# A change to a kernel

A Trainium2 kernel in Tile. Each change is traced through the code before it is run; then its result is given, and at the end why.

## The inputs

From the reference program:

~~~python
D_MODEL = 1024
BATCH = 1
SEQ = 512
DEPTH = 2
DEC_BATCH = 1
DEC_SEQ = 32
PAST_LEN = 1024
CHUNK = 64
Q_BLOCK = 128
GMLP_CHUNK = 128
D_A = D_MODEL // 4
N_A_HEADS = 4
A_HEAD = D_A // N_A_HEADS
D_B = D_MODEL // 2
N_B_HEADS = 8
V_DIM = D_B // N_B_HEADS
NOPE_DIM = 64
ROPE_DIM = 32
Q_LORA = 384
KV_LORA = 256
ROPE_THETA = 10000.0
ATTN_SCALE = (NOPE_DIM + ROPE_DIM) ** -0.5
D_C = D_MODEL // 4
N_C_BLOCKS = 4
C_HEAD = D_C // N_C_BLOCKS
LRU_CONV = 4
LRU_C = 8.0
D_MIX = D_A + D_B + D_C
IN_SPLITS = (D_A, D_A, Q_LORA, KV_LORA, ROPE_DIM, D_C, D_C)
D_IN = sum(IN_SPLITS)
D_FF = 2816
FFN_CONV = 3
ALPHA = (2.0 * DEPTH) ** 0.25
BETA = (8.0 * DEPTH) ** -0.25
LN_EPS = 1e-5
RMS_EPS = 1e-6
kernel_name = "hymba_style_gmlp_mla_rglru_streaming_step"
~~~

The reference program's inputs, by name, type and shape:

~~~text
x_prompt: float32 [1, 512, 1024]
x_sample: float32 [1, 32, 1024]
cache_kv_latent: float32 [2, 1, 1024, 256]
cache_k_rope: float32 [2, 1, 1024, 32]
state_lru_h: float32 [2, 1, 256]
state_lru_conv: float32 [2, 1, 3, 256]
state_ffn_conv: float32 [2, 1, 2, 5632]
ln1_g: float32 [2, 1024]
ln1_b: float32 [2, 1024]
ln2_g: float32 [2, 1024]
ln2_b: float32 [2, 1024]
w_in: float32 [2, 1024, 1696]
w_o: float32 [2, 1024, 1024]
gmlp_w_s: float32 [2, 4, 128, 128]
gmlp_b_s: float32 [2, 4, 128]
mla_q_norm_g: float32 [2, 384]
mla_w_uq: float32 [2, 384, 768]
mla_kv_norm_g: float32 [2, 256]
mla_w_uk: float32 [2, 256, 8, 64]
mla_w_uv: float32 [2, 256, 8, 64]
lru_conv_w: float32 [2, 4, 256]
lru_conv_b: float32 [2, 256]
lru_w_r: float32 [2, 4, 64, 64]
lru_b_r: float32 [2, 256]
lru_w_i: float32 [2, 4, 64, 64]
lru_b_i: float32 [2, 256]
lru_lam: float32 [2, 256]
ffn_w_up: float32 [2, 1024, 5632]
ffn_conv_w: float32 [2, 3, 5632]
ffn_conv_b: float32 [2, 5632]
ffn_w_down: float32 [2, 2816, 1024]
~~~

## The kernel

This version passes the check below. Parts that the changes do not touch are left out, as marked.

~~~python
from contextlib import ExitStack
import concourse.bass as bass
import concourse.tile as tile
from concourse import mybir
from concourse._compat import with_exitstack
F32 = mybir.dt.float32
F32R = mybir.dt.float32r
BF16 = mybir.dt.bfloat16
AF = mybir.ActivationFunctionType
ALU = mybir.AluOpType
AX = mybir.AxisListType
DEPTH = 2
D = 1024
SEQ = 512
DEC = 32
PAST = 1024
W = 548
HW = 274
S0 = 516
PG = 552
D_FF = 2816
# ... lines 22 to 25 left out
SCALE = 96 ** -0.5
# ... lines 27 to 33 left out
C_BS = 59
NVA = 63
C_NG1 = 63
C_NG2 = 71
F_W = 0
F_B = 132
F_ST = 176
NVF = 264
@with_exitstack
def trunk_kernel(ctx: ExitStack, tc: tile.TileContext, i, o, k):
    nc = tc.nc
# ... lines 45 to 51 stand in the diff
        return psum.tile([128, 512], F32, tag=tag, name=name, bufs={"ps": 5, "ss": 3}[tag])
    def const(shape, dt, name, bufs=1):
        return pool.tile(shape, dt, tag=name, name=name, bufs=bufs)
    def act(out, in_, func=AF.Copy, **kw):
        nc.scalar.activation(out=out, in_=in_, func=func, **kw)
    def tt(out, a, b, op, e=None):
        (e or nc.vector).tensor_tensor(out=out, in0=a, in1=b, op=op)
    def stt(out, a, s, b, op0, op1):
        nc.vector.scalar_tensor_tensor(out=out, in0=a, scalar=s, in1=b, op0=op0, op1=op1)
    def tsc(out, a, s1, s2, op0, op1=None, e=None):
        if op1 is None:
            (e or nc.vector).tensor_scalar(out=out, in0=a, scalar1=s1, scalar2=None, op0=op0)
        else:
            (e or nc.vector).tensor_scalar(out=out, in0=a, scalar1=s1, scalar2=s2, op0=op0, op1=op1)
    def split(hi, lo, src):
        act(hi, src)
        tt(lo, src, hi.bitcast(F32), ALU.subtract)
    def mm3(ps, lh, ll, rh, rl, start, stop):
        nc.tensor.matmul(ps, lh, rh, start=start, stop=False)
        nc.tensor.matmul(ps, lh, rl, start=False, stop=False)
        nc.tensor.matmul(ps, ll, rh, start=False, stop=stop)
    def load_w(src, kk, cols, name):
        wr = pool.tile([128, kk, cols], F32, tag="wr", name=name + "r", bufs=BUFS["wr"])
        nc.sync.dma_start(out=wr, in_=src)
        return wr
    def split_w(wr, kk, cols, name):
        wh = pool.tile([128, kk, cols], F32R, tag="wh", name=name + "h", bufs=BUFS["wh"])
        wl = pool.tile([128, kk, cols], F32R, tag="wl", name=name + "l", bufs=BUFS["wl"])
        split(wh, wl, wr)
        return wh, wl
    def weights(src, kk, cols, name):
        return split_w(load_w(src, kk, cols, name), kk, cols, name)
# ... lines 84 to 90 left out
    trim = const([128, 128], F32, "trim")
    nc.sync.dma_start(out=trim, in_=k["tri"])
    ropeq = const([128, 2, W], F32, "ropeq")
    nc.sync.dma_start(out=ropeq, in_=k["ropeq"])
    ropek = const([128, 2, 5, 32], F32, "ropek")
    nc.sync.dma_start(out=ropek, in_=k["ropek"])
    ones = const([128, 128], F32, "ones")
    nc.vector.memset(ones, 1.0)
    mrow = const([1, 128], BF16, "mrow")
    nc.vector.memset(mrow[:, 0:64], 1.0)
# ... lines 101 to 110 stand in the diff
    X = [[const([128, W], F32R, f"x{s}{m}") for m in range(8)] for s in ("h", "l")]
    XH, XL = X
    xd = [dram.tile([8, 128, W], F32, tag=f"xd{l}", name=f"xd{l}") for l in range(DEPTH)]
    def vec_stage(l):
        va = const([128, NVA + 16], F32, "va", 2)
        vf = const([128, NVF], F32, "vf", 1)
        kvg = const([128, 256], F32, "kvg", 1)
        nc.sync.dma_start(out=kvg, in_=i["mla_kv_norm_g"][l].rearrange("(o d) -> o d", o=1).to_broadcast([128, 256]))
        st = page("vst", tag="pp")
        ra = st[0:NVA, 0:128]
        r0 = 0
# ... lines 122 to 126 left out
        for nm in ("ln1_g", "ln1_b", "ln2_g", "ln2_b", "mla_q_norm_g"):
            put(i[nm][l].rearrange("(r p) -> r p", p=128))
        put(i["lru_conv_w"][l].rearrange("j (r p) -> (j r) p", p=128))
        for nm in ("lru_conv_b", "lru_b_r", "lru_b_i", "lru_lam"):
# ... lines 131 to 140 left out
        sp = const([128, 12], F32, "sp", 2)
# ... lines 142 to 147 left out
        nc.vector.reciprocal(out=sp[:, 6:8], in_=sp[:, 6:8])
# ... lines 149 to 157 left out
        st2 = page("vst2", tag="pp")
# ... lines 159 to 207 left out
    HV = (slice(0, HW), slice(HW, W))
    def col_weights(src, kk, name, kper=8):
        res = []
        for c in range(0, kk, kper):
            n = min(kper, kk - c)
            wh, wl = weights(src[128 * c:128 * (c + n)].rearrange("(k p) c -> p k c", p=128), n, 128, name)
            for j in range(n):
                res.append((wh, wl, j))
        return res
    def mms(ws, kts, hv, hook=None):
        bs = [bank("mm") for _ in ws]
        nk = len(kts)
        for j in range(nk):
            for b, w in zip(bs, ws):
                wh, wl, ci = w[j]
                rh, rl = kts[j]
                mm3(b[:, 0:HW], wh[:, ci, :], wl[:, ci, :], rh[:, HV[hv]], rl[:, HV[hv]], j == 0, j == nk - 1)
            if hook is not None and j == 2:
                hook()
        return [b[:, 0:HW] for b in bs]
# ... lines 228 to 236 stand in the diff
        sqs = [[page(f"sq{m}", tag="kb") for m in range(3)] for _ in range(2)]
        oc = const([128, 16], F32, "oc")
        def ev_xc(m, hv, ps):
            if hv == 0:
                act(xcb[m][:, 3:3 + HW], ps)
            else:
                act(xcb[m][:, 3 + HW:515], ps[:, 0:512 - HW])
                act(xcb[m][:, 518:550], ps[:, S0 - HW:HW])
        def ev_cq(m, hv, ps):
# ... lines 246 to 252 stand in the diff
        va, vf, kvg, sp4 = vecs[l] = vec_stage(l)
        for m in (1, 2):
            w = col_weights(win[:, 512 + 128 * m:640 + 128 * m], 8, f"wcq{m}")
            for hv in range(2):
# ... lines 257 to 263 stand in the diff
                nc.gpsimd.tensor_copy(out=x[:, 515 + j:516 + j], in_=va[:, C_CST + 2 * j + m:C_CST + 2 * j + m + 1])
            xc = page("xc", tag="pt")
            nc.gpsimd.memset(xc[:, 547:548], 0.0)
# ... lines 267 to 279 stand in the diff
            sq = [p[:, 0:HW] for p in sqs[hv]]
# ... lines 281 to 331 stand in the diff
            nc.vector.reciprocal(out=wq, in_=wq)
            act(r, r, AF.Sqrt, scale=4.0)
            tt(ig, ig, wq, ALU.mult)
            tt(ig, ig, r, ALU.mult)
            tsc(wq, wq, 2.0, -1.0, ALU.mult, ALU.add)
            hh = page("lh", tag="pt")
            nc.vector.tensor_tensor_scan(out=hh[:, 0:512], data0=wq[:, 0:512], data1=ig[:, 0:512], initial=0.0,
                                         op0=ALU.mult, op1=ALU.add)
# ... lines 340 to 346 left out
            tt(co[:, S0:W], hh[:, 515:547], co[:, S0:W], ALU.mult)
            cos_.append(co)
        for t in range(5):
            cs, n = tok(t)
            b = bank("kv")
            for j in range(8):
                wh, wl, ci = wkv[j]
                nc.tensor.matmul(b[0:n, 0:288], XH[j][:, cs], wh[:, ci, :], start=j == 0, stop=False)
# ... lines 355 to 363 stand in the diff
            act(junk[0:n, 0:256], b[0:n, 0:256], AF.Square, accum_out=sm[0:n, 0:1])
            tsc(sm[0:n, 1:2], sm[0:n, 0:1], 1.0 / 256, RMS_EPS, ALU.mult, ALU.add)
            rsqrt(sm[0:n, 2:3], sm[0:n, 1:2], sm[0:n, 3:4])
            stt(lat[0:n], b[0:n, 0:256], sm[0:n, 2:3], kvg[0:n], ALU.mult, ALU.mult)
            kr = krp[:, 96 * t:96 * t + 96]
            rt = const([128, 32], F32, "krt", 2)
            cosk, sink = ropek[0:n, 0, t, :], ropek[0:n, 1, t, :]
            nc.gpsimd.memset(kr[0:n, 0:64], 0.0)
            tt(kr[0:n, 64:96], b[0:n, 256:288], cosk, ALU.mult)
            tt(rt[0:n, 0:16], b[0:n, 272:288], sink[:, 0:16], ALU.mult)
            tt(rt[0:n, 16:32], b[0:n, 256:272], sink[:, 16:32], ALU.mult)
            tt(kr[0:n, 64:96], kr[0:n, 64:96], rt[0:n], ALU.add)
            if t < 4:
                nc.sync.dma_start(out=o[2][l, 0, 128 * t:128 * t + 128], in_=lat)
                nc.sync.dma_start(out=o[3][l, 0, 128 * t:128 * t + 128], in_=kr[:, 64:96])
            else:
# ... lines 380 to 387 stand in the diff
                for t in range(4):
                    transpose(b[:, 128 * t:128 * t + 128], lts[t][:, 128 * c:128 * c + 128])
                split(ckh[c][:, 0:512], ckl[c][:, 0:512], b)
# ... lines 391 to 482 stand in the diff
            gs = slice(128 * (pr % 2), 128 * (pr % 2) + 128)
            for hv in range(2):
# ... lines 485 to 543 stand in the diff
                for t in range(4):
                    c0 = 256 * (t % 2) + 128 * c
                    transpose(b[:, 128 * t:128 * t + 128], ga[t // 2][:, c0:c0 + 128])
                transpose(b2[:, 32 * c:32 * c + 32], ga[2][0:DEC, 128 * c:128 * c + 128])
                split(XH[c][:, 0:512], XL[c][:, 0:512], b)
                split(XH[c][:, S0:W], XL[c][:, S0:W], b2[:, 32 * c:32 * c + 32])
            b = bank("ocT")
            transpose(b[0:16, 0:128], oc)
            ocT = const([16, 128], F32, "ocT")
            act(ocT, b[0:16, 0:128])
            nc.sync.dma_start(out=o[4][l, 0].rearrange("(r p) -> r p", p=128), in_=ocT[0:2])
# ... lines 555 to 672 stand in the diff
            nc.vector.tensor_reduce(out=s[:, 3:4], in_=s[:, 0:3], axis=AX.X, op=ALU.max, negate=True)
            act(sp[g][0][:, 0:512], sp[g][0][:, 0:512], AF.Exp, bias=s[:, 3:4], accum_out=s[:, 5:6])
            act(sp[g][1][:, 0:544], sp[g][1][:, 0:544], AF.Exp, bias=s[:, 3:4], accum_out=s[:, 6:7])
            tt(s[:, 7:8], s[:, 5:6], s[:, 6:7], ALU.add)
# ... lines 677 to 721 stand in the diff
                split(XH[2 + pr][rs, S0:W], XL[2 + pr][rs, S0:W], b[rs, 64 * pr + 32 * j:64 * pr + 32 * j + 32])
    class LN:
        def __init__(self, xT, first_op, va, cg, cb, cng, spill, final):
            self.x, self.op, self.va, self.cg, self.cb, self.cng = xT, first_op, va, cg, cb, cng
            self.st = [None, None]
            self.spill = spill
            self.final = final
        def evac(self, m, hv, ps):
# ... lines 730 to 778 left out
        def stats(self, hv):
# ... lines 780 to 784 left out
            mu, v, rs, t = s, q, c, page("lnt", tag="kb")[:, 0:HW]
# ... lines 786 to 791 left out
        def apply(self, hv):
            va = self.va
            mu, rs, _ = self.st[hv]
# ... lines 795 to 812 left out
    def proj_ln(wsrc, kts, ln, name, kper, ns, pre):
# ... lines 814 to 821 left out
        for hv in range(2):
            ps = mms([w], kts, hv)[0]
# ... lines 824 to 834 left out
        for j in range(ns):
            ps = mms([ws[j]], kts, 1)[0]
# ... lines 837 to 840 left out
        def hook():
# ... lines 842 to 844 left out
    def wo_stage(l, va, pre):
# ... lines 846 to 855 left out
        nxt, hook = proj_ln(lambda m: i["w_o"][l, :, 128 * m:128 * m + 128], kts, ln, "wo", 8, 3, pre)
        return xT, nxt, hook
    def up_w(l, i_, s):
        c0 = D_FF * s + 128 * i_
        return col_weights(i["ffn_w_up"][l][:, c0:c0 + 128], 8, "wup", 8)
    def ffn(l, va, vf, xT, first, hook, pre):
# ... lines 862 to 865 left out
        for bl in range(NB):
# ... lines 867 to 898 left out
            if bl == 0:
                done = len(first)
                for hv in range(2):
                    ps = mms(first, KX, hv, hook if hv == 0 else None)
# ... lines 903 to 942 left out
        win = i["w_in"][l]
        return [col_weights(win[:, c:c + 128], 8, f"win{c}") for c in (1184, 1312, 512)]
    vecs = {}
    nxt, hook = [], None
# ... lines 947 to 949 left out
        va, vf, kvg, sp4 = vecs[l]
        xT, nxt, hook = wo_stage(l, va, lambda: [up_w(l, 0, 0), up_w(l, 0, 1), up_w(l, 1, 0)])
        nxt, hook = ffn(l, va, vf, xT, nxt, hook, (lambda: pre_in(l + 1)) if l + 1 < DEPTH else None)
# ... lines 953 to 977 left out
    ropeq = np.stack([np.tile(cos2.T, (4, 1)), np.tile(sin2.T, (4, 1))], 1) * f(SCALE)
    ropek = np.zeros((128, 2, 5, 32), f)
    for t in range(5):
        p0, n = (128 * t, 128) if t < 4 else (S0, DEC)
# ... lines 982 to 984 left out
    return dict(ident=np.eye(128, dtype=f), tri=tri, ropeq=np.ascontiguousarray(ropeq, f), ropek=ropek)
def kernel(**inputs):
# ... lines 987 to 1000 left out
    for n, shape in enumerate(_OUTS):
        outs.append(nc.dram_tensor(f"out_{n}_dram", shape, F32, kind="ExternalOutput").ap())
# ... lines 1003 to 1006 left out
~~~

## The check

Each version is built for the chip and then run in the instruction-level simulator with its race detector on. The run must end, and the outputs must be finite and agree with the reference within bounds. A version can fail by a data race, a semaphore race, a deadlock, NaN or inf, wrong values, a read of memory that it has not written, or a refusal by the build. The simulator fills memory that was never written with NaN and refuses most reads of bytes that still belong to an earlier tile. Tile gives a tile its slot at its first write; tiles of one tag take their slots in the order in which the code first writes them, while other ready work may be reordered; a deadlock over slots is found when the kernel is built.

## Change 1, to the kernel above

~~~diff
--- before.py
+++ after.py
@@ -45,7 +45,7 @@
     pool = ctx.enter_context(tc.tile_pool(name="sb", bufs=1))
     psum = ctx.enter_context(tc.tile_pool(name="ps", bufs=1, space=bass.MemoryType.PSUM))
     dram = ctx.enter_context(tc.tile_pool(name="dr", bufs=1, space=bass.MemoryType.DRAM))
-    BUFS = dict(pg=28, pt=12, kb=8, pp=6, wr=3, wh=5, wl=5)
+    BUFS = dict(pg=28, pt=12, kb=8, pp=6, cr=2, wr=2, wh=5, wl=5)
     def page(name, dt=F32, tag="pg"):
         return pool.tile([128, PG], dt, tag=tag, name=name, bufs=BUFS[tag])
     def bank(name, tag="ps"):
@@ -101,10 +101,9 @@
     nc.vector.memset(mrow[:, 64:128], 0.0)
     mcol = const([1, 64], BF16, "mcol")
     nc.vector.memset(mcol, -1e30)
-    QS = [const([128, 4, 64], F32R, f"QS{j}") for j in range(2)]
-    QR = [const([32, 8, 32], F32R, f"QR{j}") for j in range(2)]
-    for j in range(2):
-        nc.vector.memset(QS[j].bitcast(F32), 0.0)
+    QS = const([128, 4, 64], F32, "QS")
+    QR = const([32, 8, 32], F32, "QR")
+    nc.vector.memset(QS, 0.0)
     def transpose(out, in_):
         p = in_.shape[0]
         nc.tensor.transpose(out, in_, ident[0:p, 0:p])
@@ -228,9 +227,10 @@
     KX = [(XH[m], XL[m]) for m in range(8)]
     def tok(t):
         return (slice(128 * t, 128 * t + 128), 128) if t < 4 else (slice(S0, W), DEC)
+    def mm1(ps, a, b, start=True, stop=True):
+        nc.tensor.matmul(ps, a, b, start=start, stop=stop)
     def mixer(l, pre, hook):
         win = i["w_in"][l]
-        wx = pre
         xcb = [page(f"xcb{m}") for m in range(2)]
         gate = [page(f"gate{m}") for m in range(2)]
         cq = [page(f"cq{m}") for m in range(3)]
@@ -246,7 +246,7 @@
             act(cq[m][:, HV[hv]], ps)
             act(sqs[hv][m][:, 0:HW], ps, AF.Square)
         for hv in range(2):
-            ps = mms(wx, KX, hv, hook if hv == 0 else None)
+            ps = mms(pre, KX, hv, hook if hv == 0 else None)
             ev_xc(0, hv, ps[0])
             ev_xc(1, hv, ps[1])
             ev_cq(0, hv, ps[2])
@@ -257,7 +257,7 @@
                 ev_cq(m, hv, mms([w], KX, hv)[0])
         lru = []
         nc.vector.memset(oc, 0.0)
-        for m in range(2):
+        def lru_conv(m):
             x = xcb[m]
             nc.gpsimd.memset(x[:, 0:3], 0.0)
             for j in range(3):
@@ -267,13 +267,10 @@
             act(xc[:, 0:547], x[:, 0:547], AF.Identity, scale=va[:, C_CW + m:C_CW + m + 1], bias=va[:, C_CB + m:C_CB + m + 1])
             for j in range(1, 4):
                 stt(xc[:, 0:547], x[:, j:j + 547], va[:, C_CW + 2 * j + m:C_CW + 2 * j + m + 1], xc[:, 0:547], ALU.mult, ALU.add)
-            xh, xl = page("xch", F32R, "pt"), page("xcl", F32R, "pt")
-            split(xh[:, 0:W], xl[:, 0:W], xc[:, 0:W])
-            lru.append((xc, xh, xl))
-        for m in range(2):
-            w = col_weights(win[:, 1440 + 128 * m:1568 + 128 * m], 8, f"wga{m}")
-            for hv in range(2):
-                act(gate[m][:, HV[hv]], mms([w], KX, hv)[0], AF.Gelu_apprx_tanh)
+            for j in range(3):
+                nc.gpsimd.tensor_copy(out=oc[:, 4 + 2 * j + m:5 + 2 * j + m], in_=x[:, 512 + j:513 + j])
+                nc.gpsimd.tensor_copy(out=oc[:, 10 + 2 * j + m:11 + 2 * j + m], in_=x[:, 547 + j:548 + j])
+            lru.append(xc)
         cqh = [page(f"cqh{m}", F32R) for m in range(3)]
         cql = [page(f"cql{m}", F32R) for m in range(3)]
         def rms_a(hv):
@@ -281,51 +278,42 @@
             tt(sq[0], sq[0], sq[1], ALU.add)
             tt(sq[0], sq[0], sq[2], ALU.add)
             b = bank("rms")
-            nc.tensor.matmul(b[:, 0:HW], ones, sq[0], start=True, stop=True)
+            mm1(b[:, 0:HW], ones, sq[0])
             tsc(sq[1], b[:, 0:HW], 1.0 / 384, RMS_EPS, ALU.mult, ALU.add)
             rsqrt(sq[0], sq[1], sq[2])
             for m in range(3):
                 stt(cq[m][:, HV[hv]], cq[m][:, HV[hv]], va[:, C_QG + m:C_QG + m + 1], sq[0], ALU.mult, ALU.mult)
                 split(cqh[m][:, HV[hv]], cql[m][:, HV[hv]], cq[m][:, HV[hv]])
-        rms_a(0)
-        rms_a(1)
         wkv = []
         for c, n in ((0, 3), (3, 3), (6, 2)):
             wh, wl = weights(win[128 * c:128 * (c + n), 896:1184].rearrange("(k p) c -> p k c", p=128), n, 288, f"wkv{c}")
             wkv += [(wh, wl, j) for j in range(n)]
         ckh = [page(f"ckh{c}", F32R) for c in range(2)]
         ckl = [page(f"ckl{c}", F32R) for c in range(2)]
-        krh, krl = page("krh", F32R), page("krl", F32R)
+        krT = page("krT")
         lats = [page(f"lat{j}") for j in range(3)]
         lts = [lats[t // 2][:, 256 * (t % 2):256 * (t % 2) + 256] for t in range(5)]
         krs = []
-        krp = page("krp", tag="kb")
-        gw = []
+        krp = page("krp", tag="pp")
+        gw = page("gw", tag="pt")
+        gwv = gw[:, 0:512].rearrange("p (g m c) -> p g m c", g=2, m=2)
+        nc.gpsimd.memset(gw[:, 0:512], 0.0)
         for g, nm in enumerate(("lru_w_r", "lru_w_i")):
-            wr = pool.tile([128, 2, 128], F32, tag="wr", name=nm, bufs=BUFS["wr"])
-            nc.gpsimd.memset(wr, 0.0)
             for n in range(4):
                 r0 = 64 * (n % 2)
-                nc.sync.dma_start(out=wr[r0:r0 + 64, n // 2, r0:r0 + 64], in_=i[nm][l, n])
-            gw.append(split_w(wr, 2, 128, nm))
+                nc.sync.dma_start(out=gwv[r0:r0 + 64, g, n // 2, r0:r0 + 64], in_=i[nm][l, n])
         rgs = [[page("rg", tag="pt") for _ in range(2)] for _ in range(2)]
         def lru_gates(m):
-            xc, xh, xl = lru[m]
             for g in range(2):
                 for hv in range(2):
                     b = bank("gt")
-                    mm3(b[:, 0:HW], gw[g][0][:, m, :], gw[g][1][:, m, :], xh[:, HV[hv]], xl[:, HV[hv]], True, True)
+                    mm1(b[:, 0:HW], gwv[:, g, m, :], lru[m][:, HV[hv]])
                     cb = (C_BR, C_BI)[g] + m
                     act(rgs[m][g][:, HV[hv]], b[:, 0:HW], AF.Sigmoid, bias=va[:, cb:cb + 1])
         cos_ = []
         def lru_rest(m):
-            x = xcb[m]
-            xc = lru[m][0]
+            xc = lru[m]
             r, ig = rgs[m][0][:, 0:W], rgs[m][1][:, 0:W]
-            for j in range(3):
-                nc.gpsimd.tensor_copy(out=oc[:, 4 + 2 * j + m:5 + 2 * j + m], in_=x[:, 512 + j:513 + j])
-                nc.gpsimd.tensor_copy(out=oc[:, 10 + 2 * j + m:11 + 2 * j + m], in_=x[:, 547 + j:548 + j])
-            act(r, r, AF.Tanh, scale=sp4[:, m:m + 1])
             tt(ig, ig, xc[:, 0:W], ALU.mult)
             wq = page("lw", tag="pt")[:, 0:W]
             tsc(wq, r, 1.0, None, ALU.add)
@@ -355,9 +343,11 @@
                 nc.tensor.matmul(b[0:n, 0:288], XL[j][:, cs], wh[:, ci, :], start=False, stop=False)
                 nc.tensor.matmul(b[0:n, 0:288], XH[j][:, cs], wl[:, ci, :], start=False, stop=j == 7)
             if t == 0:
-                lru_gates(0)
-            if t == 2:
-                lru_gates(1)
+                rms_a(0)
+            if t == 1:
+                rms_a(1)
+            if t in (2, 3):
+                lru_conv(t - 2)
             lat = lts[t]
             junk = page("sqj", tag="pp")
             sm = const([128, 8], F32, "smk", 3)
@@ -380,8 +370,8 @@
                 nc.sync.dma_start(out=o[7][l, 0], in_=lat[0:n])
                 nc.sync.dma_start(out=o[8][l, 0], in_=kr[0:n, 64:96])
             krs.append(kr)
-        csT = const([128, 2, 96], F32R, "csT")
-        csn = const([DEC, 2, 256], F32R, "csn")
+        csT = const([128, 96], F32, "csT")
+        csn = const([DEC, 256], F32, "csn")
         def kv_post():
             for c in range(2):
                 b = bank("ckT")
@@ -391,92 +381,61 @@
             b = bank("krT")
             for t in range(4):
                 transpose(b[0:96, 128 * t:128 * t + 128], krs[t])
-            split(krh[64:96, 0:512], krl[64:96, 0:512], b[64:96])
+            act(krT[64:96, 0:512], b[64:96])
             b = bank("csT")
             for c in range(2):
                 transpose(b[:, 32 * c:32 * c + 32], lts[4][0:DEC, 128 * c:128 * c + 128])
             transpose(b[0:32, 64:96], krs[4][0:DEC, 64:96])
-            split(csT[:, 0, 0:64], csT[:, 1, 0:64], b[:, 0:64])
-            split(csT[0:32, 0, 64:96], csT[0:32, 1, 64:96], b[0:32, 64:96])
-            split(csn[:, 0], csn[:, 1], lts[4][0:DEC])
-        wsn = pool.tile([128, 4, 128], F32, tag="wr", name="wsn", bufs=BUFS["wr"])
-        nc.sync.dma_start(out=wsn, in_=i["gmlp_w_s"][l].rearrange("h i j -> i h j"))
-        wst = page("wst", tag="pp")
-        wsh, wsl = page("wsh", F32R, "kb"), page("wsl", F32R, "kb")
-        def ws_post():
-            b = bank("wsT")
-            for h in range(4):
-                transpose(b[:, 128 * h:128 * h + 128], wsn[:, h, :])
-            tt(wst[:, 0:512].rearrange("p (h c) -> p h c", h=4), b.rearrange("p (h c) -> p h c", h=4),
-               trim.rearrange("p (o c) -> p o c", o=1).to_broadcast([128, 4, 128]), ALU.mult)
-            split(wsh[:, 0:512], wsl[:, 0:512], wst[:, 0:512])
-        wuv = []
-        for c in range(4):
-            wh, wl = weights(win[256 * c:256 * c + 256, 0:512].rearrange("(k p) c -> p k c", p=128), 2, 512, f"wuv{c}")
-            wuv += [(wh, wl, 0), (wh, wl, 1)]
-        guv = []
-        vH = [page("vH", F32R, "kb") for _ in range(2)]
-        vL = [page("vL", F32R, "kb") for _ in range(2)]
-        vs = page("vs", F32R, "kb")
-        for t in range(5):
-            cs, n = tok(t)
-            b = bank("uv")
-            for j in range(8):
-                wh, wl, ci = wuv[j]
-                nc.tensor.matmul(b[0:n], XH[j][:, cs], wh[:, ci, :], start=j == 0, stop=False)
-                nc.tensor.matmul(b[0:n], XL[j][:, cs], wh[:, ci, :], start=False, stop=False)
-                nc.tensor.matmul(b[0:n], XH[j][:, cs], wl[:, ci, :], start=False, stop=j == 7)
-            g = page(f"guv{t}")
-            act(g[0:n, 0:512], b[0:n], AF.Gelu_apprx_tanh)
-            guv.append(g)
-            if t < 4:
-                cc = slice(256 * (t % 2), 256 * (t % 2) + 256)
-                split(vH[t // 2][:, cc], vL[t // 2][:, cc], g[:, 256:512])
-            else:
-                split(vs[0:DEC, 0:256], vs[0:DEC, 256:512], g[0:DEC, 256:512])
-                nc.sync.dma_start(out=o[9][l, 0], in_=g[0:DEC, 256:512])
-            if t == 0:
-                kv_post()
-                lru_rest(0)
-            if t == 1:
-                ws_post()
-            if t == 2:
-                lru_rest(1)
-        ukr = load_w(i["mla_w_uk"][l].rearrange("(c p) h d -> p c (h d)", p=128), 2, 512, "wuk")
-        ukTh = [page(f"ukTh{c}", F32R, "pt") for c in range(2)]
-        ukTl = [page(f"ukTl{c}", F32R, "pt") for c in range(2)]
-        for c in range(2):
-            b = bank("ukT")
-            for pr in range(4):
-                transpose(b[:, 128 * pr:128 * pr + 128], ukr[:, c, 128 * pr:128 * pr + 128])
-            split(ukTh[c][:, 0:512], ukTl[c][:, 0:512], b)
-        for m in range(2):
-            split(XH[6 + m], XL[6 + m], cos_[m][:, 0:W])
+            nc.gpsimd.tensor_copy(out=csn, in_=lts[4][0:DEC])
+            act(csT[:, 0:64], b[:, 0:64])
+            act(csT[0:32, 64:96], b[0:32, 64:96])
+        ukr, uvr = [[page(f"{nm}{c}") for c in range(2)] for nm in ("ukr", "uvr")]
+        for nm, tl in (("mla_w_uk", ukr), ("mla_w_uv", uvr)):
+            for c in range(2):
+                nc.sync.dma_start(out=tl[c][:, 0:512], in_=i[nm][l, 128 * c:128 * c + 128].rearrange("p h d -> p (h d)"))
         uqs = i["mla_w_uq"][l].rearrange("(k p) (h d) -> p k h d", p=128, h=8)
         def uq_chunk(h0, nh, d0, nd, name):
             wr = pool.tile([128, 3, 256], F32, tag="wr", name=name + "r", bufs=BUFS["wr"])
             for kk in range(3):
                 nc.sync.dma_start(out=wr[:, kk, :].rearrange("p (h d) -> p h d", h=nh), in_=uqs[:, kk, h0:h0 + nh, d0:d0 + nd])
             return split_w(wr, 3, 256, name)
-        qh = [page(f"qh{h}", F32R) for h in range(8)]
-        ql = [page(f"ql{h}", F32R) for h in range(8)]
         wrope = uq_chunk(0, 8, 64, 32, "wuqr")
+        for m in range(2):
+            w = col_weights(win[:, 1440 + 128 * m:1568 + 128 * m], 8, f"wga{m}")
+            for hv in range(2):
+                act(gate[m][:, HV[hv]], mms([w], KX, hv)[0], AF.Gelu_apprx_tanh)
+            if m == 0:
+                kv_post()
+                lru_gates(0)
+            else:
+                lru_gates(1)
+        for m in range(2):
+            r = rgs[m][0][:, 0:W]
+            act(r, r, AF.Tanh, scale=sp4[:, m:m + 1])
         wnope = [uq_chunk(4 * g, 4, 0, 64, f"wuqn{g}") for g in range(2)]
-        rhl = []
+        qT = [page(f"q{h}") for h in range(8)]
+        rq = []
         for g in range(2):
-            rh, rl = page("rqh", F32R, "pt"), page("rql", F32R, "pt")
+            r1 = page("rq", tag="pp")
             for hv in range(2):
                 b = bank("qr")
                 gs = slice(128 * g, 128 * g + 128)
                 for j in range(3):
                     mm3(b[:, 0:HW], wrope[0][:, j, gs], wrope[1][:, j, gs], cqh[j][:, HV[hv]], cql[j][:, HV[hv]], j == 0, j == 2)
-                sh, r1 = page("qsh", tag="pp"), page("qr1", tag="pp")
+                sh = page("qsh", tag="pp")
+                rr = r1[:, HV[hv]]
                 nc.vector.stream_shuffle(sh[:, 0:HW], b[:, 0:HW], [(x + 16) % 32 for x in range(32)])
-                tt(r1[:, 0:HW], b[:, 0:HW], ropeq[:, 0, HV[hv]], ALU.mult)
+                tt(rr, b[:, 0:HW], ropeq[:, 0, HV[hv]], ALU.mult)
                 tt(sh[:, 0:HW], sh[:, 0:HW], ropeq[:, 1, HV[hv]], ALU.mult)
-                tt(r1[:, 0:HW], r1[:, 0:HW], sh[:, 0:HW], ALU.add)
-                split(rh[:, HV[hv]], rl[:, HV[hv]], r1[:, 0:HW])
-            rhl.append((rh, rl))
+                tt(rr, rr, sh[:, 0:HW], ALU.add)
+            rq.append(r1)
+        def ukT_post():
+            for c in range(2):
+                b = bank("ukT")
+                for pr in range(4):
+                    transpose(b[:, 128 * pr:128 * pr + 128], ukr[c][:, 128 * pr:128 * pr + 128])
+                act(ukT[c][:, 0:512], b)
+        ukT = [page(f"ukT{c}", tag="pt") for c in range(2)]
         for pr in range(4):
             e, od = 2 * pr, 2 * pr + 1
             wn = wnope[pr // 2]
@@ -485,59 +444,156 @@
                 b = bank("qn")
                 for j in range(3):
                     mm3(b[:, 0:HW], wn[0][:, j, gs], wn[1][:, j, gs], cqh[j][:, HV[hv]], cql[j][:, HV[hv]], j == 0, j == 2)
-                act(qh[e][:, HV[hv]], b[:, 0:HW], scale=SCALE)
-                stt(ql[e][:, HV[hv]], b[:, 0:HW], SCALE, qh[e][:, HV[hv]].bitcast(F32), ALU.mult, ALU.subtract)
-            for j, q in enumerate((qh, ql)):
-                nc.gpsimd.tensor_copy(out=QS[j][0:64, pr, 0:32], in_=q[e][0:64, S0:W].bitcast(F32))
-                nc.gpsimd.tensor_copy(out=QS[j][64:128, pr, 32:64], in_=q[e][64:128, S0:W].bitcast(F32))
-                nc.sync.dma_start(out=q[od][0:64, 0:W].bitcast(F32), in_=q[e][64:128, 0:W].bitcast(F32))
-                r = rhl[pr // 2][j]
-                for h in (e, od):
-                    p0 = 32 * (h % 4)
-                    nc.sync.dma_start(out=q[h][64:96, 0:W].bitcast(F32), in_=r[p0:p0 + 32, 0:W].bitcast(F32))
-                    nc.sync.dma_start(out=QR[j][:, h, :].bitcast(F32), in_=r[p0:p0 + 32, S0:W].bitcast(F32))
-        ukh, ukl = split_w(ukr, 2, 512, "wuk")
-        uvh, uvl = weights(i["mla_w_uv"][l].rearrange("(c p) h d -> p c (h d)", p=128), 2, 512, "wuvv")
+                act(qT[e][:, HV[hv]], b[:, 0:HW], scale=SCALE)
+            nc.gpsimd.tensor_copy(out=QS[0:64, pr, 0:32], in_=qT[e][0:64, S0:W])
+            nc.gpsimd.tensor_copy(out=QS[64:128, pr, 32:64], in_=qT[e][64:128, S0:W])
+            nc.sync.dma_start(out=qT[od][0:64, 0:W], in_=qT[e][64:128, 0:W])
+            r = rq[pr // 2]
+            for h in (e, od):
+                p0 = 32 * (h % 4)
+                nc.sync.dma_start(out=qT[h][64:96, 0:W], in_=r[p0:p0 + 32, 0:W])
+                nc.sync.dma_start(out=QR[:, h, :], in_=r[p0:p0 + 32, S0:W])
+            if pr == 0:
+                ukT_post()
+        def wtile(nm, tag):
+            return pool.tile([128, 2, 512], F32R, tag=tag, name=nm, bufs=BUFS[tag])
+        uvh, uvl = wtile("uvh", "wh"), wtile("uvl", "wl")
+        for c in range(2):
+            split(uvh[:, c, :], uvl[:, c, :], uvr[c][:, 0:512])
         def k_pair(pr):
-            kh = [page("kh", F32R, "kb") for _ in range(2)]
-            kl = [page("kl", F32R, "kb") for _ in range(2)]
+            kk = [page("k", tag="kb") for _ in range(2)]
             b = bank("kn")
             for c in range(2):
                 cs = slice(128 * pr, 128 * pr + 128)
                 mm3(b, ukh[:, c, cs], ukl[:, c, cs], ckh[c][:, 0:512], ckl[c][:, 0:512], c == 0, c == 1)
-            split(kh[0][:, 0:512], kl[0][:, 0:512], b)
-            for t_, r in ((kh, krh), (kl, krl)):
-                nc.sync.dma_start(out=t_[1][0:64, 0:512].bitcast(F32), in_=t_[0][64:128, 0:512].bitcast(F32))
-                for j in range(2):
-                    nc.sync.dma_start(out=t_[j][64:96, 0:512].bitcast(F32), in_=r[64:96, 0:512].bitcast(F32))
-            return kh, kl
-        ga = [page(f"ga{j}", tag="pt") for j in range(3)]
-        for h in range(4):
-            b = bank("gs")
-            wc = slice(128 * h, 128 * h + 128)
-            bs = va[:, C_BS + h:C_BS + h + 1]
-            for tp in range(2):
-                pv = b[:, 128 * tp:128 * tp + 128].rearrange("p (n d) -> p n d", n=2)
-                v3 = [v[tp][:, 0:512].rearrange("p (n d) -> p n d", n=2)[:, :, 64 * h:64 * h + 64] for v in (vH, vL)]
-                mm3(pv, wsh[:, wc], wsl[:, wc], v3[0], v3[1], True, True)
-                for t in range(2):
-                    c0 = 256 * t + 64 * h
-                    stt(ga[tp][:, c0:c0 + 64], pv[:, t, :], bs, guv[2 * tp + t][:, 64 * h:64 * h + 64], ALU.add, ALU.mult)
-            ps2 = b[0:DEC, 256:320]
-            mm3(ps2, wsh[0:DEC, 128 * h:128 * h + 32], wsl[0:DEC, 128 * h:128 * h + 32],
-                vs[0:DEC, 64 * h:64 * h + 64], vs[0:DEC, 256 + 64 * h:320 + 64 * h], True, True)
-            stt(ga[2][0:DEC, 64 * h:64 * h + 64], ps2, bs[0:DEC], guv[4][0:DEC, 64 * h:64 * h + 64], ALU.add, ALU.mult)
-        ps_s = sample_scores(l, ukTh, ukTl, csT)
-        vph = [pool.tile([128, 2, 512], F32R, tag="wh", name=f"vph{j}", bufs=BUFS["wh"]) for j in range(2)]
-        vpl = [pool.tile([128, 2, 512], F32R, tag="wl", name=f"vpl{j}", bufs=BUFS["wl"]) for j in range(2)]
-        for t in range(4):
+            act(kk[0][:, 0:512], b)
+            nc.sync.dma_start(out=kk[1][0:64, 0:512], in_=kk[0][64:128, 0:512])
+            for j in range(2):
+                nc.sync.dma_start(out=kk[j][64:96, 0:512], in_=krT[64:96, 0:512])
+            return kk
+        vp = [page(f"vp{t}") for t in range(4)]
+        def v_tile(t):
             b = bank("vp")
             cs = slice(128 * t, 128 * t + 128)
             for c in range(2):
                 mm3(b, ckh[c][:, cs], ckl[c][:, cs], uvh[:, c, :], uvl[:, c, :], c == 0, c == 1)
-            split(vph[t // 2][:, t % 2, :], vpl[t // 2][:, t % 2, :], b)
+            nc.vector.tensor_copy(out=vp[t][:, 0:512], in_=b)
+        for t in range(4):
+            v_tile(t)
+        ukh, ukl = wtile("ukh", "wh"), wtile("ukl", "wl")
+        for c in range(2):
+            split(ukh[:, c, :], ukl[:, c, :], ukr[c][:, 0:512])
         ks = {0: k_pair(0)}
-        def gm_post():
+        wst = page("wst", tag="kb")
+        wsp = page("wsn", tag="kb")
+        wsn = wsp[:, 0:512].rearrange("p (h j) -> p h j", h=4)
+        nc.sync.dma_start(out=wsn, in_=i["gmlp_w_s"][l].rearrange("h i j -> i h j"))
+        def ws_post():
+            b = bank("wsT")
+            for h in range(4):
+                transpose(b[:, 128 * h:128 * h + 128], wsn[:, h, :])
+            tt(wst[:, 0:512].rearrange("p (h c) -> p h c", h=4), b.rearrange("p (h c) -> p h c", h=4),
+               trim.rearrange("p (o c) -> p o c", o=1).to_broadcast([128, 4, 128]), ALU.mult)
+        ss = sample_scores(l, ukT, csT)
+        sp = next(ss)
+        def st1(h):
+            kk = ks[h // 2][h % 2]
+            pn = []
+            p01 = page("p01", tag="pp")
+            for qb in range(4):
+                n = 128 * qb + 128
+                b = bank("s", "ss")
+                cs = slice(128 * qb, 128 * qb + 128)
+                mm1(b[:, 0:n], qT[h][0:96, cs], kk[0:96, 0:n], True, False)
+                mm1(b[:, n - 64:n], mrow, mcol, False, True)
+                sm = const([128, 4], F32, "sma", 6)
+                nc.vector.tensor_reduce(out=sm[:, 0:1], in_=b[:, 0:n], axis=AX.X, op=ALU.max, negate=True)
+                p = (p01[:, 0:128], p01[:, 128:384])[qb] if qb < 2 else page("p", tag="pp")[:, 0:n]
+                act(p, b[:, 0:n], AF.Exp, bias=sm[:, 0:1], accum_out=sm[:, 2:3])
+                nc.vector.reciprocal(out=sm[:, 3:4], in_=sm[:, 2:3])
+                tsc(p, p, sm[:, 3:4], None, ALU.mult)
+                pn.append(p)
+            return pn
+        ovs = {}
+        def st2(h, pn):
+            pr, j = h // 2, h % 2
+            if j == 1:
+                ovs[pr] = bank("ov")
+            ov = ovs[pr]
+            pts = [page("pt0", tag="pt"), page("pt1", tag="pt"), page("pt2", tag="pt")]
+            pend = []
+            def pv(kt, ph):
+                if j == 1:
+                    mm1(ov[:, 128 * kt:512], vp[kt][:, 128 * pr:128 * pr + 128], ph, kt == 0, kt == 3)
+                else:
+                    mm1(ov[0:64, 128 * kt:512], vp[kt][:, 128 * pr:128 * pr + 64], ph, kt == 0, kt == 3)
+            for kt in range(4):
+                n = 512 - 128 * kt
+                b = bank("pT")
+                for qb in range(kt, 4):
+                    transpose(b[:, 128 * (qb - kt):128 * (qb - kt) + 128], pn[qb][:, 128 * kt:128 * kt + 128])
+                c0 = 256 if kt == 3 else 0
+                ph = pts[min(kt, 2)][:, c0:c0 + n]
+                act(ph, b[:, 0:n])
+                pend.append((kt, ph))
+                if kt >= 1:
+                    pv(*pend.pop(0))
+            yield
+            pv(*pend.pop(0))
+            if j == 0:
+                split(XH[2 + pr][:, 0:512], XL[2 + pr][:, 0:512], ov)
+        order = [1, 0, 3, 2, 5, 4, 7, 6]
+        pns = {}
+        wuv = []
+        for c in range(4):
+            wh, wl = weights(win[256 * c:256 * c + 256, 0:512].rearrange("(k p) c -> p k c", p=128), 2, 512, f"wuv{c}")
+            wuv += [(wh, wl, 0), (wh, wl, 1)]
+        guv = [page(f"guv{t}") for t in range(5)]
+        def uv_tile(t):
+            cs, n = tok(t)
+            b = bank("uv")
+            for j in range(8):
+                wh, wl, ci = wuv[j]
+                nc.tensor.matmul(b[0:n], XH[j][:, cs], wh[:, ci, :], start=j == 0, stop=False)
+                nc.tensor.matmul(b[0:n], XL[j][:, cs], wh[:, ci, :], start=False, stop=False)
+                nc.tensor.matmul(b[0:n], XH[j][:, cs], wl[:, ci, :], start=False, stop=j == 7)
+            act(guv[t][0:n, 0:512], b[0:n], AF.Gelu_apprx_tanh)
+            if t == 4:
+                nc.sync.dma_start(out=o[9][l, 0], in_=guv[4][0:DEC, 256:512])
+        lru_rest(0)
+        lru_rest(1)
+        next(ss)
+        uv_tile(0)
+        next(ss)
+        uv_tile(1)
+        uv_tile(2)
+        next(ss, None)
+        pns[1] = st1(1)
+        uv_tile(3)
+        ks[1] = k_pair(1)
+        pns[0] = st1(0)
+        uv_tile(4)
+        ws_post()
+        for m in range(2):
+            split(XH[6 + m], XL[6 + m], cos_[m][:, 0:W])
+        ga = [page(f"ga{j}", tag="pt") for j in range(3)]
+        def gmlp():
+            for h in range(4):
+                b = bank("gs")
+                wc = slice(128 * h, 128 * h + 128)
+                bs = va[:, C_BS + h:C_BS + h + 1]
+                hc = slice(64 * h, 64 * h + 64)
+                for t in range(4):
+                    pv = b[:, 64 * t:64 * t + 64]
+                    mm1(pv, wst[:, wc], guv[t][:, 256 + 64 * h:320 + 64 * h])
+                ps2 = b[0:DEC, 256:320]
+                mm1(ps2, wst[0:DEC, 128 * h:128 * h + 32], guv[4][0:DEC, 256 + 64 * h:320 + 64 * h])
+                for t in range(4):
+                    c0 = 256 * (t % 2) + 64 * h
+                    stt(ga[t // 2][:, c0:c0 + 64], b[:, 64 * t:64 * t + 64], bs, guv[t][:, hc], ALU.add, ALU.mult)
+                stt(ga[2][0:DEC, hc], ps2, bs[0:DEC], guv[4][0:DEC, hc], ALU.add, ALU.mult)
+                if h % 2:
+                    yield
             b2 = bank("gsT")
             for c in range(2):
                 b = bank("gaT")
@@ -555,118 +611,76 @@
             nc.sync.dma_start(out=o[10][l, 0].rearrange("(r p) -> r p", p=128), in_=ocT[2:4])
             nc.sync.dma_start(out=o[5][l, 0].rearrange("j (r p) -> (j r) p", p=128), in_=ocT[4:10])
             nc.sync.dma_start(out=o[11][l, 0].rearrange("j (r p) -> (j r) p", p=128), in_=ocT[10:16])
-        def st1(h):
-            kh, kl = ks[h // 2]
-            j = h % 2
-            pn = []
-            p01 = page("p01", tag="pp")
-            for qb in range(4):
-                n = 128 * qb + 128
-                b = bank("s", "ss")
-                cs = slice(128 * qb, 128 * qb + 128)
-                mm3(b[:, 0:n], qh[h][0:96, cs], ql[h][0:96, cs], kh[j][0:96, 0:n], kl[j][0:96, 0:n], True, False)
-                nc.tensor.matmul(b[:, n - 64:n], mrow, mcol, start=False, stop=True)
-                sm = const([128, 4], F32, "sma", 6)
-                nc.vector.tensor_reduce(out=sm[:, 0:1], in_=b[:, 0:n], axis=AX.X, op=ALU.max, negate=True)
-                p = (p01[:, 0:128], p01[:, 128:384])[qb] if qb < 2 else page("p", tag="pp")[:, 0:n]
-                act(p, b[:, 0:n], AF.Exp, bias=sm[:, 0:1], accum_out=sm[:, 2:3])
-                nc.vector.reciprocal(out=sm[:, 3:4], in_=sm[:, 2:3])
-                tsc(p, p, sm[:, 3:4], None, ALU.mult)
-                pn.append(p)
-            return pn
-        def st2(h, pn):
-            pr, j = h // 2, h % 2
-            ov = bank("ov")
-            pts = [(page("pth0", F32R, "pt"), page("ptl0", F32R, "pt")), (page("pth1", F32R, "pt"), page("ptl1", F32R, "pt")),
-                   (page("pth2", F32R, "pt"), page("ptl2", F32R, "pt"))]
-            pend = []
-            def pv(kt, ph, pl):
-                vc = slice(128 * pr, 128 * pr + 128)
-                mm3(ov[:, 128 * kt:512], vph[kt // 2][:, kt % 2, vc], vpl[kt // 2][:, kt % 2, vc], ph, pl, kt == 0, kt == 3)
-            for kt in range(4):
-                n = 512 - 128 * kt
-                b = bank("pT")
-                for qb in range(kt, 4):
-                    transpose(b[:, 128 * (qb - kt):128 * (qb - kt) + 128], pn[qb][:, 128 * kt:128 * kt + 128])
-                ph, pl = pts[min(kt, 2)]
-                c0 = 256 if kt == 3 else 0
-                split(ph[:, c0:c0 + n], pl[:, c0:c0 + n], b[:, 0:n])
-                pend.append((kt, ph[:, c0:c0 + n], pl[:, c0:c0 + n]))
-                if kt >= 1:
-                    pv(*pend.pop(0))
-            yield
-            pv(*pend.pop(0))
-            rs = slice(64 * j, 64 * j + 64)
-            split(XH[2 + pr][rs, 0:512], XL[2 + pr][rs, 0:512], ov[rs])
-        so = sample_out(l, ps_s, uvh, uvl, csn)
-        pns = {0: st1(0)}
+        gm = gmlp()
+        so = sample_out(l, sp, csn)
         tail = None
-        for h in range(8):
-            if h % 2 == 0 and h + 2 < 8:
-                ks[h // 2 + 1] = k_pair(h // 2 + 1)
-            if h + 1 < 8:
-                pns[h + 1] = st1(h + 1)
+        for n_, h in enumerate(order):
+            if n_ % 2 == 0 and n_ >= 2 and n_ + 2 < 8:
+                ks[n_ // 2 + 1] = k_pair(n_ // 2 + 1)
+            if n_ + 2 < 8:
+                pns[order[n_ + 2]] = st1(order[n_ + 2])
             if tail is not None:
                 next(tail, None)
             tail = st2(h, pns.pop(h))
             next(tail)
-            if h == 0:
-                gm_post()
-            if h >= 2:
+            if n_ < 3:
+                next(gm, None)
+            else:
                 next(so, None)
         next(tail, None)
         for _ in so:
             pass
-    def sample_scores(l, ukTh, ukTl, csT):
+    def cache_page(l, n):
+        r = page("cr", tag="cr")
+        rv = r[:, 0:512].rearrange("p (t c) -> p t c", t=2)
+        nc.sync.dma_start(out=rv, in_=i["cache_kv_latent"][l, 0, 256 * n:256 * n + 256].rearrange("(t p) c -> p t c", p=128))
+        return rv
+    def sample_scores(l, ukT, csT):
+        rk = page("crk", tag="kb")
+        rkv = rk[:, 0:256].rearrange("p (t c) -> p t c", t=8)
+        nc.sync.dma_start(out=rkv, in_=i["cache_k_rope"][l, 0].rearrange("(t p) c -> p t c", p=128))
+        sp = [[page(f"sp{g}{j}") for j in range(2)] for g in range(2)]
+        yield sp
         b = bank("ql")
         for c in range(2):
             for pr in range(4):
                 cs = slice(128 * pr, 128 * pr + 128)
-                mm3(b[:, 256 * c + 64 * pr:256 * c + 64 * pr + 64], ukTh[c][:, cs], ukTl[c][:, cs],
-                    QS[0][:, pr, :], QS[1][:, pr, :], True, True)
-        qlh, qll = page("qlh", F32R, "pt"), page("qll", F32R, "pt")
-        split(qlh[:, 0:512], qll[:, 0:512], b)
-        raw = []
+                mm1(b[:, 256 * c + 64 * pr:256 * c + 64 * pr + 64], ukT[c][:, cs], QS[:, pr, :])
+        ql = page("ql", tag="pt")
+        act(ql[:, 0:512], b)
+        sm = [const([128, 12], F32, "sms", 2) for _ in range(2)]
+        qr = [QR[:, 4 * g:4 * g + 4, :].rearrange("p h t -> p (h t)") for g in range(2)]
         for j in range(2):
-            r = pool.tile([128, 4, 256], F32, tag="wr", name=f"cr{j}", bufs=BUFS["wr"])
-            nc.sync.dma_start(out=r, in_=i["cache_kv_latent"][l, 0, 512 * j:512 * j + 512].rearrange("(t p) c -> p t c", p=128))
-            raw.append(r)
-        rk = pool.tile([128, 8, 32], F32, tag="wr", name="crk", bufs=BUFS["wr"])
-        nc.sync.dma_start(out=rk, in_=i["cache_k_rope"][l, 0].rearrange("(t p) c -> p t c", p=128))
-        sp = [[page(f"sp{g}{j}") for j in range(2)] for g in range(2)]
-        cT = [[None] * 2 for _ in range(2)]
-        kT = [None] * 2
-        sm = [const([128, 12], F32, "sms", 2) for _ in range(2)]
-        qr = [[QR[a][:, 4 * g:4 * g + 4, :].rearrange("p h t -> p (h t)") for a in range(2)] for g in range(2)]
-        for j in range(2):
+            cT = []
+            raw = [cache_page(l, 2 * j + t) for t in range(2)]
             for c in range(2):
                 b = bank("cT")
                 for t in range(4):
-                    transpose(b[:, 128 * t:128 * t + 128], raw[j][:, t, 128 * c:128 * c + 128])
-                ch, cl = page("cTh", F32R, "pt"), page("cTl", F32R, "pt")
-                split(ch[:, 0:512], cl[:, 0:512], b)
-                cT[j][c] = (ch, cl)
+                    transpose(b[:, 128 * t:128 * t + 128], raw[t // 2][:, t % 2, 128 * c:128 * c + 128])
+                ch = page("cT", tag="pt")
+                act(ch[:, 0:512], b)
+                cT.append(ch)
             b = bank("kT")
             for t in range(4):
-                transpose(b[0:32, 128 * t:128 * t + 128], rk[:, 4 * j + t, :])
-            ch, cl = page("kTh", F32R, "pt"), page("kTl", F32R, "pt")
-            split(ch[0:32, 0:512], cl[0:32, 0:512], b[0:32])
-            kT[j] = (ch, cl)
+                transpose(b[0:32, 128 * t:128 * t + 128], rkv[:, 4 * j + t, :])
+            kT = page("kT", tag="pt")
+            nc.vector.tensor_copy(out=kT[0:32, 0:512], in_=b[0:32])
             for g in range(2):
                 b = bank("sc")
                 for c in range(2):
                     cs = slice(256 * c + 128 * g, 256 * c + 128 * g + 128)
-                    mm3(b, qlh[:, cs], qll[:, cs], cT[j][c][0][:, 0:512], cT[j][c][1][:, 0:512], c == 0, False)
-                mm3(b, qr[g][0], qr[g][1], kT[j][0][0:32, 0:512], kT[j][1][0:32, 0:512], False, True)
+                    mm1(b, ql[:, cs], cT[c][:, 0:512], c == 0, False)
+                mm1(b, qr[g], kT[0:32, 0:512], False, True)
                 act(sp[g][j][:, 0:512], b)
                 nc.vector.tensor_reduce(out=sm[g][:, j:j + 1], in_=b, axis=AX.X, op=ALU.max)
+            yield
         b = bank("sc2")
         for g in range(2):
             pv = b[:, 64 * g:64 * g + 32]
             for c in range(2):
                 cs = slice(256 * c + 128 * g, 256 * c + 128 * g + 128)
-                mm3(pv, qlh[:, cs], qll[:, cs], csT[:, 0, 32 * c:32 * c + 32], csT[:, 1, 32 * c:32 * c + 32], c == 0, False)
-            mm3(pv, qr[g][0], qr[g][1], csT[0:32, 0, 64:96], csT[0:32, 1, 64:96], False, True)
+                mm1(pv, ql[:, cs], csT[:, 32 * c:32 * c + 32], c == 0, False)
+            mm1(pv, qr[g], csT[0:32, 64:96], False, True)
             s = sm[g]
             act(sp[g][1][:, 512:544], pv)
             nc.vector.tensor_reduce(out=s[:, 2:3], in_=pv, axis=AX.X, op=ALU.max)
@@ -677,45 +691,45 @@
             nc.vector.reciprocal(out=s[:, 8:9], in_=s[:, 7:8])
             tsc(sp[g][0][:, 0:512], sp[g][0][:, 0:512], s[:, 8:9], None, ALU.mult)
             tsc(sp[g][1][:, 0:544], sp[g][1][:, 0:544], s[:, 8:9], None, ALU.mult)
-        return sp
-    def sample_out(l, sp, uvh, uvl, csn):
+    def sample_out(l, sp, csn):
         ol = None
         for j in range(2):
-            ch, cl = weights(i["cache_kv_latent"][l, 0, 512 * j:512 * j + 512].rearrange("(t p) c -> p t c", p=128), 4, 256, f"cn{j}")
             for t2 in range(2):
+                cn = cache_page(l, 2 * j + t2)
                 b = bank("spT")
                 for t in range(2):
                     for g in range(2):
                         c0 = 256 * t + 128 * g
                         k0 = 128 * (2 * t2 + t)
                         transpose(b[:, c0:c0 + 128], sp[g][j][:, k0:k0 + 128])
-                ph, pl = page("sph", F32R), page("spl", F32R)
-                split(ph[:, 0:512], pl[:, 0:512], b)
+                ph = page("sph", tag="kb")
+                act(ph[:, 0:512], b)
                 yield
                 if ol is None:
                     ol = bank("ol")
                 for t in range(2):
                     for c in range(2):
-                        mm3(ol[:, 256 * c:256 * c + 256], ch[:, 2 * t2 + t, 128 * c:128 * c + 128], cl[:, 2 * t2 + t, 128 * c:128 * c + 128],
-                            ph[:, 256 * t:256 * t + 256], pl[:, 256 * t:256 * t + 256], j == 0 and t2 == 0 and t == 0 and c == 0, False)
+                        mm1(ol[:, 256 * c:256 * c + 256], cn[:, t, 128 * c:128 * c + 128],
+                            ph[:, 256 * t:256 * t + 256], j == 0 and t2 == 0 and t == 0 and c == 0, False)
         b = bank("spT2")
         for g in range(2):
             transpose(b[0:32, 128 * g:128 * g + 128], sp[g][1][:, 512:544])
-        ph, pl = page("sph", F32R), page("spl", F32R)
-        split(ph[0:32, 0:256], pl[0:32, 0:256], b[0:32, 0:256])
+        ph = page("sph", tag="kb")
+        act(ph[0:32, 0:256], b[0:32, 0:256])
         yield
-        oh, olo = page("olh", F32R), page("oll", F32R)
         for c in range(2):
-            mm3(ol[:, 256 * c:256 * c + 256], csn[:, 0, 128 * c:128 * c + 128], csn[:, 1, 128 * c:128 * c + 128],
-                ph[0:32, 0:256], pl[0:32, 0:256], False, c == 1)
-        split(oh[:, 0:512], olo[:, 0:512], ol)
+            mm1(ol[:, 256 * c:256 * c + 256], csn[0:DEC, 128 * c:128 * c + 128], ph[0:32, 0:256], False, c == 1)
+        oh = page("olh", tag="kb")
+        act(oh[:, 0:512], ol)
         yield
+        uvr = [page(f"uvs{c}", tag="cr") for c in range(2)]
+        for c in range(2):
+            nc.sync.dma_start(out=uvr[c][:, 0:512], in_=i["mla_w_uv"][l, 128 * c:128 * c + 128].rearrange("p h d -> p (h d)"))
         b = bank("so")
         for pr in range(4):
             for c in range(2):
                 cs = slice(128 * pr, 128 * pr + 128)
-                os = slice(256 * c + 64 * pr, 256 * c + 64 * pr + 64)
-                mm3(b[:, 64 * pr:64 * pr + 64], uvh[:, c, cs], uvl[:, c, cs], oh[:, os], olo[:, os], c == 0, c == 1)
+                mm1(b[:, 64 * pr:64 * pr + 64], uvr[c][:, cs], oh[:, 256 * c + 64 * pr:256 * c + 64 * pr + 64], c == 0, c == 1)
         for pr in range(4):
             for j in range(2):
                 rs = slice(64 * j, 64 * j + 64)
~~~

### Trace

1. The hunks, in order.
- BUFS: new tag `cr`=2; `wr` goes from 3 to 2.
- `QS`, `QR` become single F32 tiles.
- `mm1` is added, a single matmul; `wx` is replaced by `pre`.
- The conv loop becomes `lru_conv(m)`, the `oc` copies move into it, and the `xch`/`xcl` split goes.
- `rms_a` moves into the kv loop; `krT` is one page; `krp` moves from `kb` to `pp`; `gw` is one `pt` page.
- The kv loop calls `rms_a` at t=0,1 and `lru_conv` at t=2,3.
- `csT`, `csn` become F32; `ukr`/`uvr` are `pg` pages; the gate loop, Tanh and `rq` (`pp`) move; `ukT` is on `pt`.
- `qT`, `k` (`kb`), `vp` (`pg`) become F32; `st1`, `st2` share `ov` per pair; `uv_tile` and `gmlp` are interleaved.
- The head loop runs `order` with `st1` two heads ahead; `cache_page` uses `cr`; `sample_scores` becomes a generator.
- `sample_out` uses `cr` and `kb` pages.

2. Space. A page is 552×4 = 2208 B, so `cr` adds 4416 B. The largest `wr` tile is [128,8,128] F32, 4096 B, and one slot goes. `QS`, `QR`, `csn` halve. The total shrinks. Matmul operand pairs are F32 with F32 in `mm1`, a pairing that `ones` with `sq[0]` already had, and F32R with F32R in `mm3`.

3. Does `wh`=5 hold? `pre` holds 3 slots until the second `mms` ends, then `wcq1`, `wcq2` pass through. `wkv` takes 3, and `wrope` is the 4th. `wga0` is the 5th, and `wga1` follows after the kv loop has freed `wkv`. With `wnope` the live set is `wrope` plus 2. `uvh` dies at `v_tile(3)` and `ukh` lives to `k_pair(3)`. `wuv` adds 4, giving `ukh`+4 = 5. This fits exactly. Each `wr` tile is split at once, so 2 slots suffice.

4. Does `kb`=8 hold? The six `sqs` pages die in `rms_a`. After that come k0 (2), `wsn`, `crk`, k1 (2) and `wst`, 7 in total. `crk` dies at the second cache trip and `wsn` dies at `ws_post`. At n_=2, k2 is written after k0 has died at `st1(0)`; k1 has its last read at `st1(order[3]=2)` in n_=1. At n_=4, k3 is written with k2 and `sph` live: 5. No shortage arises.

5. Does `pg`=28 hold? At the q stage the live pages are gate 2, cqh/cql 6, ckh/ckl 4, krT 1, ukr/uvr 4 and qT 8, which is 25. At `v_tile`, cqh/cql are gone (19) and vp makes 23. After the splits, uvr/ukr are free (19). `lru_rest` may add 2 `co` pages and frees the gates. `sp` adds 4 and `guv` adds 5, at most 28 to 30 before credit for the gates, so 28 with it. `qT[1]` dies before `guv[3]` is written, which leaves margin. The allocation of `co` is in lines left out.

6. Does `pt`=12 hold? Before `lru_rest` the live pages are gw, xc 2, rgs 4 and ukT 2; gw dies at `lru_gates(1)`, leaving 8. `lru_rest(0)` adds `lw` and `lh`: 10. In the head loop, `ga` 3 plus `pts` 3 plus the previous tail's page stay under 12.

7. Does `pp`=6 hold up to attention? In the kv loop `krp` and `sqj` are live. `krp` dies in `kv_post`. At the rope stage `rq` 2 and one `qsh` are live. All are read out before `st1`.

8. Does `pp`=6 hold in attention? Each `st1` takes three `pp` pages: `p01`, then `page("p", tag="pp")` for qb=2 and for qb=3. Their last readers are the transposes in `st2(h)`: `pn[qb][:, 128 * kt:...]`.
- `pns[1] = st1(1)` takes 3 pages, and `pns[0] = st1(0)` takes 3 more. All 6 slots are live, and no `st2` has yet been written.
- At n_=0, h=1: the `k_pair` condition is false. `n_ + 2 < 8` is true, so `st1(order[2])` = `st1(3)` is written before `st2(1)`. It needs a 7th, 8th and 9th page.
- The passing code ran one head ahead, with `pns = {0: st1(0)}` and then `st1(h + 1)` before `st2(h)`. That is exactly 6 pages. The new depth is 9 in code order.

9. Can reordering by Tile free the slots? `act(p, ...)` of `st1(3)` qb=0 waits for a `pp` slot. The slots come free through the transposes of `st2(1)`, which come later in the code.
- These need `pn` of head 1 (ready) and `bank("pT")` on tag `ps`. `st1` uses only tag `ss` for PSUM.
- The first writes on tag `ps` before `pT` are `uv`(3), `kn`, `uv`(4) and `wsT`. None of these depends on `st1(3)`.
- `p01` of head 1 has its last read at kt=1 (`pn[1]`), the qb=2 page at kt=2, and the qb=3 page at kt=3.
- `pts` are on tag `pt`. `ga` was created earlier, but `gmlp` writes it after `st2(1)`. In write order pt0, pt1, pt2 come first, so nothing blocks them.
- Bank use in `st2(1)` is pT0, pT1, ov, pT2, pT3, with each pT freed by its `act`. This is within 5.
- In the stalled `st1(3)`, three `ss` banks are written (qb=0..2) with their reduces. The qb=3 matmul waits for an `ss` slot. `sma` has 6 slots, and earlier tiles died at `tsc`.
- The stalled instructions lack a slot at their first write, so the scheduler has not yet placed them in an engine queue. The `st2(1)` work is ready and may go ahead. No tag order ties it behind `st1(3)`.
The excess of step 8 resolves by reordering and is not a cycle.

10. Later trips. At n_=1, `st1(2)` waits on `st2(0)`, which needs ps banks after `gs` h=0,1. Those need `wst`, `guv` and `ga`, all independent of `st1`. At n_=2, `k_pair(2)` needs `kb` slots: k1 (held by `st1(3)`, `st1(2)`) 2, `wst` 1, new 2, so there is room. At n_=5 and n_=6, `ol`, `ov`, one spT and two pT peak at 5, and each pT frees on its own `act`. `cr`: each `cn` is read before the second later `cache_page`, and the `uvs` pair follows cn3's matmuls.

11. The shared `ov`. The odd head runs first, with `start` at kt=0, and writes all 128 rows: rows 64:128 are correct and rows 0:64 are junk. Its tail `pv(3)` is traced by `next(tail, None)` before `st2` of the even head. The even head's `start=True` on `ov[0:64, 0:512]` clears bits only there. The Trainium skill, "PSUM — Partial Sum Buffer", states that the zero region is the bank times the quadrants written. Rows 0:64 are overwritten, rows 64:128 keep their data, and the split at j==0 reads both.

12. Written before read. `gw[:, 0:512]` is memset before the block DMAs. `lru[m]` exists from t=2,3, before `lru_gates`. The Tanh on `r` precedes `lru_rest`. `ukT` is defined before `ukT_post` is called, and `ukh` before `k_pair(0)`. `kk[0][64:96]` is overwritten after the DMA has read rows 64:128; Tile orders the pair. `csT[0:32, 64:96]` is the only rope part read. `XH[6+m]` is overwritten after `uv_tile(4)`. `XH[2]` is split at n_=2, after every read of X. `sp[g][1][:, 512:544]` is written in the last `next(ss, None)`. `gm` gets 3 `next` calls for 2 yields plus the tail, so the outputs are issued. In `gmlp` each `mm1` is a closed group in its own columns.

13. Weighing. No data, flag or space fault was found. The riskiest place is `pns[order[n_ + 2]] = st1(order[n_ + 2])`, which asks for 9 `pp` pages of 6 in code order. It is closed by `b = bank("s", "ss")`, which keeps `st1` off the `ps` tag that `st2` needs, so `st2` can run first and free the pages. Tight counts on `pg` and `wh` leave a slot deadlock as the main alternative. The forecast is a pass.

Verdict before the run: it passes the check (chance of passing: 57 in 100).

### Result

The version passed the check.

## Why change 1 passed

A near version deadlocked:

~~~text
DeadlockException: Deadlock detected!
Tile oc_7748 (needed by I-8153, InstMemset from kernel.py::259) is waiting for a slot of tag 'oc' (without tag= or offset=, a tile's tag is its name) of pool 'sb' (bufs=1); all of that tag's slots are held by oc_286.
Tile wuv3h_1416 (needed by I-1418, InstActivation from kernel.py::56) is waiting for a slot of tag 'wh' of pool 'sb' (bufs=5); all of that tag's slots are held by ukh_1358, uvh_1360, wuv0h_1398, wuv1h_1404, wuv2h_1410.
Tile wo2r_2576 (needed by I-2577, InstDMACopy from kernel.py::75) is waiting for a slot of tag 'wr' of pool 'sb' (bufs=3); all of that tag's slots are held by wo0r_2456, wo1r_2514, wuv3r_1414.
[cut]
~~~

From that version to this one (the hunks that bear on the fault; 2 others are left out):

~~~diff
--- before.py
+++ after.py
@@ -458,8 +458,7 @@
         def wtile(nm, tag):
             return pool.tile([128, 2, 512], F32R, tag=tag, name=nm, bufs=BUFS[tag])
-        ukh, ukl, uvh, uvl = wtile("ukh", "wh"), wtile("ukl", "wl"), wtile("uvh", "wh"), wtile("uvl", "wl")
-        for h_, l_, r_ in ((ukh, ukl, ukr), (uvh, uvl, uvr)):
-            for c in range(2):
-                split(h_[:, c, :], l_[:, c, :], r_[c][:, 0:512])
+        uvh, uvl = wtile("uvh", "wh"), wtile("uvl", "wl")
+        for c in range(2):
+            split(uvh[:, c, :], uvl[:, c, :], uvr[c][:, 0:512])
         def k_pair(pr):
             kk = [page("k", tag="kb") for _ in range(2)]
@@ -481,4 +479,10 @@
                 mm3(b, ckh[c][:, cs], ckl[c][:, cs], uvh[:, c, :], uvl[:, c, :], c == 0, c == 1)
             nc.vector.tensor_copy(out=vp[t][:, 0:512], in_=b)
+        for t in range(4):
+            v_tile(t)
+        ukh, ukl = wtile("ukh", "wh"), wtile("ukl", "wl")
+        for c in range(2):
+            split(ukh[:, c, :], ukl[:, c, :], ukr[c][:, 0:512])
+        ks = {0: k_pair(0)}
         wst = page("wst", tag="kb")
         wsp = page("wsn", tag="kb")
@@ -557,17 +561,13 @@
             if t == 4:
                 nc.sync.dma_start(out=o[9][l, 0], in_=guv[4][0:DEC, 256:512])
-        uv_tile(0)
         lru_rest(0)
         lru_rest(1)
         next(ss)
+        uv_tile(0)
+        next(ss)
         uv_tile(1)
-        next(ss)
-        v_tile(0)
-        v_tile(1)
         uv_tile(2)
         next(ss, None)
         pns[1] = st1(1)
-        v_tile(2)
-        v_tile(3)
         uv_tile(3)
         ks[1] = k_pair(1)
~~~

The tightest place is tag `wh` with `wh=5`. `uv_tile(0)` reads all four `wuv` tiles in one accumulation group (`for j in range(8)` over `wuv[j]`), and `ukh` stays live to the last `k_pair`. That is 4 + 1 = 5, so `uvh` must be free before `wuv3h` is written.

This version ensures it with `for t in range(4): v_tile(t)`, placed before `ukh, ukl = wtile(...)` and before the `wuv` loop. After the split that fills it, `v_tile` is the only reader of `uvh`, so its slot is released first.

The near version split `ukh` and `uvh` together and called `v_tile(0)` to `v_tile(3)` after `uv_tile(0)`. Six tiles were wanted, and the message names them: `wuv3h_1416` waits for `wh`, held by `ukh_1358, uvh_1360, wuv0h_1398, wuv1h_1404, wuv2h_1410`. `uvh` waits for the `vp` banks of `v_tile`. Those share tag `ps` with the `uv` bank and come later in the code. The check's rule is that tiles of one tag are first written in code order. The message is cut, so the `ps` link is likely and is read from the code: the `uv` group cannot close without `wuv3h`, so `guv[0]` is not written. The pages that the `sc` banks drain into (`sp`) share tag `pg` with `guv[0]` and are first written after it, so those banks stay held and, with the `uv` banks, fill the five `ps` slots before `v_tile(0)`. The waits on `oc` and `wr` follow; `wuv3r_1414` holds `wr` until `wuv3h` is split.

On a chip. No chip run of this version is shown, and a pass in the simulator leaves that open.

The trace in hindsight. Step 3 decided it: `uvh` dies at `v_tile(3)`, then `ukh` + 4 = 5. Step 9 closed the `pp` excess of 9 pages over 6; the build found no cycle there.

Step 4 holds: `gmlp` reads `wst` for the last time at n_=1, and k2 has its last read at `st1(order[5]=4)` in n_=3, so the 5 slots counted at n_=4 are an upper count.

Step 5 is false: "At `v_tile`, cqh/cql are gone (19) and vp makes 23". `uvr` is read out by its split before `v_tile`: 17, then 21. It did not count the kv stage, where `xcb`, `cq` and `lats` are live (they are read out before `qT` is written), rested on the left-out `co`, and guessed "28 to 30"; the pass settles that `pg=28` suffices.

Step 2 is false in one point: not every `mm1` pair is F32 with F32, since `mm1(b[:, n - 64:n], mrow, mcol, False, True)` takes two BF16 tiles; the code before the change ran that BF16 matmul too. Step 1 is loose in "`st1`, `st2` share `ov` per pair": `st1` does not touch `ov`, and it is the two `st2` calls of a pair that share it.

To carry over. When several weight tiles of one tag must be live together for one accumulation group, count every other tile of that tag still live at that point. Check that the last reader of each tile to be freed does not wait for the group, by data, by a fixed order, or for a slot of a tag, in PSUM or SBUF, that the group holds up.
